# A change to a kernel

A Trainium2 kernel in raw Bass. Each change is traced through the code before it is run; then its result is given, and at the end why.

## The inputs

From the reference program:

~~~python
D_MODEL = 1024
BATCH = 1
SEQ = 512
DEPTH = 2
DEC_BATCH = 8
DEC_SEQ = 1
PAST_LEN = 2048
PAGE_SIZE = 128
N_A = DEPTH // 2
N_B = DEPTH - N_A
RWKV_HEAD = 64
RWKV_H = D_MODEL // RWKV_HEAD
DECAY_LORA = 64
AAA_LORA = 64
N_MIX = 6
GN_EPS = 64e-5
MLA_H = 8
QK_NOPE = 128
QK_ROPE = 64
V_HEAD = 128
Q_LORA = 384
KV_LORA = 256
ROPE_THETA = 10000.0
ATTN_SCALE = (QK_NOPE + QK_ROPE) ** -0.5
Q_BLOCK = 128
EPS = 1e-6
kernel_name = "yoco_rwkv7_mla_step"
_drawn_inputs = setup_inputs
def setup_inputs(seed: int = 0) -> dict:
    key = jax.random.key(seed)
    ks = iter(jax.random.split(key, 64))
    def nrm(shape, scale=1.0):
        return jax.random.normal(next(ks), shape, jnp.float32) * scale
    D = D_MODEL
    n_pages = PAST_LEN // PAGE_SIZE
    n_used = DEC_BATCH * n_pages
    n_phys = n_used + n_used // 4
    page_table = jax.random.permutation(next(ks), n_phys)[:n_used].reshape(DEC_BATCH, n_pages).astype(jnp.int32)
    H, K = RWKV_H, RWKV_HEAD
    return {
        "x_prompt": nrm((BATCH, SEQ, D)),
        "x_sample": nrm((DEC_BATCH, DEC_SEQ, D)),
        "c_prompt": nrm((BATCH, D)),
        "c_sample": nrm((DEC_BATCH, D)),
        "state_wkv": nrm((N_A, DEC_BATCH, H, K, K), 0.3),
        "state_shift": nrm((N_A, DEC_BATCH, D)),
        "cache_kv_latent": nrm((n_phys, PAGE_SIZE, KV_LORA)),
        "cache_k_rope": nrm((n_phys, PAGE_SIZE, QK_ROPE)),
        "page_table": page_table,
        "ada_w": nrm((DEPTH, D, 3 * D), 0.5 * D ** -0.5),
        "ada_b": nrm((DEPTH, 3 * D), 0.02),
        "norm_pre": 1.0 + nrm((DEPTH, D), 0.02),
        "norm_post": 1.0 + nrm((DEPTH, D), 0.02),
        "a_mu": jax.random.uniform(next(ks), (N_A, N_MIX, D), jnp.float32),
        "a_w_in": nrm((N_A, 4, D, D), D ** -0.5),
        "a_w0": -2.0 + nrm((N_A, D), 0.5),
        "a_w1": nrm((N_A, D, DECAY_LORA), D ** -0.5),
        "a_w2": nrm((N_A, DECAY_LORA, D), 0.5 * DECAY_LORA ** -0.5),
        "a_a0": nrm((N_A, D), 0.3),
        "a_a1": nrm((N_A, D, AAA_LORA), D ** -0.5),
        "a_a2": nrm((N_A, AAA_LORA, D), 0.5 * AAA_LORA ** -0.5),
        "a_k_k": 0.85 + nrm((N_A, D), 0.02),
        "a_k_a": 1.0 + nrm((N_A, D), 0.02),
        "a_r_k": nrm((N_A, H, K), 0.1),
        "a_gn_w": 1.0 + nrm((N_A, D), 0.02),
        "a_gn_b": nrm((N_A, D), 0.02),
        "a_w_out": nrm((N_A, D, D), D ** -0.5),
        "kv_ada_w": nrm((D, 2 * D), 0.5 * D ** -0.5),
        "kv_ada_b": nrm((2 * D,), 0.02),
        "kv_norm": 1.0 + nrm((D,), 0.02),
        "kv_w_a": nrm((D, KV_LORA + QK_ROPE), D ** -0.5),
        "kv_a_norm": 1.0 + nrm((KV_LORA,), 0.02),
        "kv_w_b": nrm((KV_LORA, MLA_H, QK_NOPE + V_HEAD), KV_LORA ** -0.5),
        "b_w_in": nrm((N_B, D, Q_LORA + MLA_H * V_HEAD), D ** -0.5),
        "b_q_norm": 1.0 + nrm((N_B, Q_LORA), 0.02),
        "b_w_q": nrm((N_B, Q_LORA, MLA_H, QK_NOPE + QK_ROPE), Q_LORA ** -0.5),
        "b_w_out": nrm((N_B, MLA_H * V_HEAD, D), (MLA_H * V_HEAD) ** -0.5),
    }
def setup_inputs(seed=0):
    import zlib
    import numpy as np
    out = dict(_drawn_inputs(seed))
    spreads = {}
    factors = {'norm_post': 4.63, 'a_gn_w': 6.062, 'a_gn_b': 6.429, 'kv_norm': 3.155, 'b_q_norm': 6.515}
    for name, (base, spread) in spreads.items():
        noise = np.random.default_rng([zlib.crc32(name.encode()), seed]).standard_normal(out[name].shape)
        drawn = base * np.exp(spread * noise) if base else spread * noise
        out[name] = __import__('jax').numpy.asarray(drawn.astype(out[name].dtype))
    for name, factor in factors.items():
        out[name] = (out[name] * factor).astype(out[name].dtype)
    return out
~~~

## The kernel

This version passes the check below. Parts that the changes do not touch are left out, as marked.

~~~python
from contextlib import ExitStack
import numpy as np
import concourse.bass as bass
from concourse import mybir
F32 = mybir.dt.float32
I32 = mybir.dt.int32
ALU = mybir.AluOpType
ACT = mybir.ActivationFunctionType
AX_X = mybir.AxisListType.X
P = 128
D = 1024
KT = D // P
T = 512
NS = 8
N = T + NS
HALF = N // 2
HD = 64
PAIRS = D // P
C = 64
NCH = T // C
TT = T // P
# ... lines 22 to 27 left out
H = 8
NOPE = 128
ROPE = 64
QL = 384
QT = QL // P
KVL = 256
ROPE_THETA = 10000.0
SCALE = float(NOPE + ROPE) ** -0.5
PAGE = 128
NPAGES = 16
PAST = NPAGES * PAGE
# ... lines 39 to 46 left out
M_SH0, M_SC0, M_G0, M_SH1, M_SC1, M_G1, M_SHK, M_SCK = (KT * i for i in range(8))
E05 = float(np.exp(np.float32(-0.5)))
ADA_FIRST = 4
# ... lines 50 to 56 stand in the diff
        def sb(name, shape, dt=F32):
            return ctx.enter_context(nc.sbuf_tensor(name, shape, dt))
        def sem(name):
            return ctx.enter_context(nc.semaphore(name))
        ring = sb("ring", [P, 3, 4096])
        R0 = sb("R0", [P, KT, N])
        R1 = sb("R1", [P, KT, N])
        R2 = sb("R2", [P, KT, N])
        XM = sb("XM", [P, 4, KT, N])
        vecs = sb("vecs", [P, NVEC, KT])
        ident = sb("ident", [P, P])
        ones = sb("ones", [P, P])
        cT = sb("cT", [P, KT, 1 + NS])
        adab = sb("adab", [P, MOD_TILES])
        mod = sb("mod", [P, MOD_TILES, 1 + NS])
        A0 = sb("A0", [P, KT, 1 + NS])
        decbuf = sb("decbuf", [P, 8, PAIRS, NS])
        arena = sb("arena", [P, ARENA])
        def cutter(flat, size):
            used = [0]
            def cut(n):
                a = flat[:, used[0]:used[0] + n]
                used[0] += n
                assert used[0] <= size, (used[0], size)
                return a
            return cut
# ... lines 83 to 124 left out
        pj = ctx.enter_context(nc.psum_tensor("pj", [P, 2, 2, 512], F32))
        bk = ctx.enter_context(nc.psum_tensor("bk", [P, 4, 512], F32))
# ... lines 127 to 140 left out
        QP = R2g[:, 0:4 * N].rearrange("p (i n) -> p i n", i=4)
# ... lines 142 to 145 left out
        cutB = cutter(arena, ARENA)
        shared = arena[:, 0:2 * N + 10 * ROPE + 4 * 384]
        cosT, sinT = cutB(N), cutB(N)
# ... lines 149 to 175 stand in the diff
        sa = cutD(HD)
        yd = cutD(HD)
# ... lines 178 to 180 left out
        orow = shared[0:NS, 1680:1680 + 512]
        laterow = shared[0:9, 2192:2192 + 512]
        R1g = R1[:, :, :].rearrange("p a b -> p (a b)")
        CKg = [R1g[:, 0:4096], ring[:, 1, :], ring[:, 0, :]]
        CRg = [ring[:, 2, i * 1024:(i + 1) * 1024] for i in range(3)]
        CK = [x.rearrange("p (t c) -> p t c", t=NPAGES) for x in CKg]
# ... lines 187 to 197 stand in the diff
        s_ada = [sem("ada_group_loaded0"), sem("ada_group_loaded1")]
        s_adl = [sem("ada_group_between_pairs0"), sem("ada_group_between_pairs1")]
# ... lines 200 to 268 left out
        s_acc = sem("squares_added")
# ... lines 270 to 273 left out
        s_cb = sem("second_half_constants_loaded")
# ... lines 275 to 278 left out
        s_kvn = sem("kv_tile_ready")
        s_kvt = sem("kv_tile_turned")
        s_kvs = sem("kv_tile_turned_stored")
# ... lines 282 to 290 left out
        s_bw = [sem("b_w_out_loaded0"), sem("b_w_out_loaded1")]
        s_sm = sem("attention_scores_done")
        s_sd1 = sem("attention_row_max")
        s_sa1 = sem("attention_exp_done")
        s_sd2 = sem("attention_rows_scaled")
        s_pt1 = sem("attention_rows_turned")
        s_pa1 = sem("attention_rows_turned_stored")
        s_po = sem("attention_output_done")
        s_pog = sem("attention_output_gated")
        s_kt = sem("cache_tiles_turned")
# ... lines 301 to 317 stand in the diff
        stream = [("ada", LATE), ("w_out", 0), ("w_out", 1), ("ada", LATE + 1), ("ada", LATE + 2), ("ada", LATE + 3),
                  ("b_w_in", 0), ("b_w_in", 1), ("b_w_in", 2), ("kv_w_a", 0), ("w_q", 0), ("w_q", 1), ("uk", 0)]
# ... lines 320 to 325 left out
        def late_rows(i):
            return pj[0:9, 1, 0, :] if i == 0 else bk[0:9, 0, :]
# ... lines 328 to 335 stand in the diff
                return s_wu, g - LATE + 1
            return {"w_out": (s_om, KT) if g else (s_ow, 1), "kv_w_a": (s_kvm, 5), "b_w_in": (s_bm, QT + 4 * g),
# ... lines 338 to 341 left out
            def mark(ins, s=None):
                s = own if s is None else s
                count[id(s)] = count.get(id(s), 0) + 1
                ins.then_inc(s, 1)
                return s, count[id(s)]
            def then(ins, s=None):
                eng.wait_ge(*mark(ins, s))
            return then, mark
        def store_state(sp, m):
            sp.wait_ge(s_Soa, m + 1)
            for h in range(2):
                sp.dma_start(o["wkv_p"][2 * m + h], Sout[h * HD:(h + 1) * HD, h * HD:(h + 1) * HD]).then_inc(s_Sst, 16)
        @block.sync
        def _(sp):
            for name, dst in (("cT", cT[:, :, :]), ("ident", ident[:, :]), ("ones", ones[:, :]),
                              ("vecs", vecs[:, :, :]), ("adab", adab[:, :])):
                sp.dma_start(dst, d[name]).then_inc(s_const, 16)
            for g in range(ADA_FIRST):
                if g == 1:
                    sp.dma_start(R0[:, :, :], d["xT"]).then_inc(s_x, 16)
                if g >= 2:
                    sp.wait_ge(s_ada_mm, g - 1)
                sp.dma_start(ring[:, g % 2, :], d["ada"][g]).then_inc(s_ada[g % 2], 16)
            def pair_weights(m):
                sp.dma_start(ring[:, m % 2, :], d["w_in"][m]).then_inc(s_pw[m % 2], 16)
                sp.dma_start(lora2[:, m % 2, :], d["lora2"][m]).then_inc(s_pw[m % 2], 16)
            def ada_group(j):
                sp.dma_start(ring[:, j % 2, :], d["ada"][ADA_FIRST + j]).then_inc(s_adl[j % 2], 16)
            def load(n):
                name, g = stream[n]
                src = d[name][g]
                sp.dma_start(ring[:, n % 3, 0:src.shape[1]], src).then_inc(s_w[n % 3], 16)
            for m in range(2):
                sp.wait_ge(s_ada_mm, ADA_FIRST - 1 + m)
                pair_weights(m)
            for m in range(PAIRS):
                if m == PAIRS - 1:
                    load(0)
                sp.wait_ge(s_pjm, NUSE * m + U_G + 1)
                ada_group(m)
                if m == PAIRS - 1:
                    sp.dma_start(Sd, d["Sd"]).then_inc(s_sd, 16)
                sp.wait_ge(s_ada_mm, ADA_FIRST + m + 1)
# ... lines 385 to 388 left out
                store_state(sp, m)
            sp.wait_ge(s_yT, PAIRS)
            sp.wait_ge(s_pp, 3 * PAIRS)
            sp.wait_ge(s_pa, 4 * PAIRS)
            sp.wait_ge(s_dq, 32)
            load(2)
            sp.dma_start(R0[:, :, :], d["xT"]).then_inc(s_xr, 16)
# ... lines 396 to 415 stand in the diff
            sp.wait_ge(s_y, 16 * KT // 2)
            sp.wait_ge(s_Sst, 32 * PAIRS)
            sp.wait_ge(s_store, 16)
            sp.wait_ge(s_dso, 16)
            sp.wait_ge(s_kvo, 160)
        @block.scalar
        def _(act):
# ... lines 423 to 425 left out
            for name, dst in (("scanm", scanm), ("maskM", maskM), ("lowm", lowm), ("lv1", lv1), ("lvm", lvm),
                              ("id64", id64), ("bones", bones)):
                act.dma_start(dst, d[name]).then_inc(s_mask, 16)
# ... lines 429 to 564 left out
            for hp in range(2):
                act.dma_start(dq[hp * HD:(hp + 1) * HD], dturn[0:HD, :, hp * HD:(hp + 1) * HD]).then_inc(s_dq, 16)
# ... lines 567 to 597 left out
            for hp in range(2):
                act.dma_start(ydt[0:HD, hp * HD:(hp + 1) * HD], yd[hp * HD:(hp + 1) * HD]).then_inc(s_ydm, 16)
# ... lines 600 to 620 left out
            for t in range(QT + KT):
                act.wait_ge(s_bm, t + 1)
                if t < QT:
                    mark(A(two(SQ[:, t, :]), pjs[t % 2], ACT.Square), s_nq)
                    mark(A(two(qa[:, t, :]), pjs[t % 2], ACT.Identity), s_ba)
                else:
                    g = GATE[:, t - QT, :]
                    then(A(two(g), pjs[t % 2], ACT.Exp, scale=-1.0))
                    then(A(g, g, ACT.Ln, bias=1.0))
                    mark(A(g, g, ACT.Exp, scale=-1.0), s_ba)
# ... lines 631 to 633 left out
            for t in range(5):
                n = P if t < TT else NS
                act.wait_ge(s_kvm, t + 1)
                then(A(rtmp[0:n, 0:KVL], bk[0:n, t % 2, 0:KVL], ACT.Square, accum_out=kss[0:n, 0:1]), s_kva)
                act.wait_ge(s_kvd, t + 1)
                then(A(kss[0:n, 1:2], kss[0:n, 1:2], ACT.Ln))
# ... lines 640 to 646 stand in the diff
            for t in range(H):
# ... lines 648 to 655 stand in the diff
                mark(A(KN[:, t, :], pj[:, t % 2, 0, :], ACT.Identity), s_ba)
            for t in range(2 * TT):
                act.wait_ge(s_bm, base + H + t + 1)
                mark(A(VN[:, t // 2, (t % 2) * 512:(t % 2) * 512 + 512], bk[:, t % 2, :], ACT.Identity), s_ba)
            act.wait_ge(s_bm, base + H + 2 * TT + 1)
            mark(A(qlat, bk[:, 2, 0:2 * H * NS].rearrange("p (a h s) -> p a h s", a=2, h=H), ACT.Identity), s_ba)
# ... lines 662 to 669 stand in the diff
                act.wait_ge(s_po, n)
                mark(A(PTb[:, 0:n % TT + 1, :], bk[:, 1, 0:w].rearrange("p (b q) -> p b q", q=P), ACT.Identity), s_pa1)
# ... lines 672 to 701 stand in the diff
            out_tile(1, SPL)
            out_rows_turned(1)
# ... lines 704 to 707 left out
        def _(pe):
            mm, tr = nc.tensor.matmul, nc.tensor.transpose
            pe.wait_ge(s_const, 80)
            def first_ada_turn(g):
# ... lines 712 to 714 left out
                for t in range(ADA_MT):
                    last = tr(bk[:, 2 + g % 2, 9 * t:9 * t + 9], arow[g % 2][:, t * P:(t + 1) * P], ident[0:9, 0:9])
# ... lines 717 to 804 left out
            def chunk_products(m, half):
# ... lines 806 to 813 left out
                for h in range(2):
                    r = slice(h * HD, (h + 1) * HD)
                    for u in range(4):
                        t, cp = 2 * half + u // 2, u % 2
                        ch = 2 * t + cp
                        for a, x in ((0, Bt), (1, Kt_)):
                            c0 = (u // 2) * 256 + a * P
# ... lines 821 to 899 left out
            def norm(m):
# ... lines 901 to 904 left out
                tr(bk[:, 3, 0:P], SS[0], ident[:, :]).then_inc(s_So, 1)
# ... lines 906 to 991 left out
            def out_weights(layer, g):
# ... lines 993 to 996 left out
                else:
                    w = WO[g]
                    pe.wait_ge(s_bw[g], 16)
# ... lines 1000 to 1038 left out
            tr(pj[:, 1, 1, 0:HD], ydt[0:HD, :], ident[0:HD, 0:HD]).then_inc(s_ydt, 1)
# ... lines 1040 to 1086 left out
            def kv_turn(t):
                c = P if t < TT else NS
                pe.wait_ge(s_kvn, t + 1)
                pe.wait_ge(s_kvs, t)
# ... lines 1091 to 1094 left out
            for t in range(5):
                c = P if t < TT else NS
                if t >= 2:
                    pe.wait_ge(s_kvn, t - 1)
# ... lines 1099 to 1106 left out
            for u in range(16):
# ... lines 1108 to 1115 left out
                elif u < 12:
                    pe.wait_ge(s_ba, B_PE)
                    pe.wait_ge(s_kvn, 5)
                    pe.wait_ge(s_kvs, 5)
# ... lines 1120 to 1132 left out
            for h in range(H):
                if h >= 2:
                    pe.wait_ge(s_ba, B_PE + h - 1)
                for a in range(2):
                    last = mm(pj[:, h % 2, 0, :], uk[:, a, h * P:(h + 1) * P], ckvT[:, a, 0:T], start=(a == 0), stop=(a == 1))
# ... lines 1138 to 1140 left out
            for t in range(2 * TT):
                if t >= 2:
                    pe.wait_ge(s_ba, B_PE + H + t - 1)
                for a in range(2):
                    last = mm(bk[:, t % 2, :], ckvT[:, a, (t // 2) * P:(t // 2 + 1) * P],
# ... lines 1146 to 1148 left out
            for a in range(2):
                for h in range(H):
                    c0 = (a * H + h) * NS
                    last = mm(bk[:, 2, c0:c0 + NS], ukT[:, h, a * P:(a + 1) * P], QN[:, h, T:N], start=True, stop=True)
# ... lines 1153 to 1169 stand in the diff
                pe.wait_ge(s_pa1, n + 1)
                if q == 0:
                    pe.wait_ge(s_pog, h)
                for b in range(q + 1):
                    last = mm(bk[:, 2, q * P:(q + 1) * P], VN[:, b, h * P:(h + 1) * P], PTb[:, b, :], start=(b == 0), stop=(b == q))
                last.then_inc(s_po, 1)
            def turn_cache(n):
                s, g = n // TT, n % TT
                v = s % 3
                if g == 0:
                    pe.wait_ge(s_ck[v], 32 * (s // 3 + 1))
                pe.wait_ge(s_kta, n)
                pe.wait_ge(s_ktd, n)
                for k in range(4):
# ... lines 1184 to 1259 stand in the diff
                              start=(a == 0), stop=(a == 1))
            last.then_inc(s_do, 1)
# ... lines 1262 to 1269 left out
        def _(pool):
            then, mark = counter(pool, s_pool)
            G = nc.gpsimd
            pool.wait_ge(s_const, 80)
            then(G.tensor_scalar(nw0, vecs[:, V_W0, :], -1.0, None, ALU.mult), s_zp)
# ... lines 1275 to 1286 left out
            for m in range(PAIRS):
# ... lines 1288 to 1300 left out
                for q, x in enumerate((rT, kmT, vT, kkT, bT, ecum, bon[v], gT[v])):
                    last = G.tensor_copy(decbuf[:, q, m, :], x[:, T:N])
# ... lines 1303 to 1305 left out
            bi = lambda q: dq[:, q, :].unsqueeze(1).to_broadcast([P, HD, HD])
            bj = lambda x: x.unsqueeze(2).to_broadcast([P, HD, HD])
            pool.wait_ge(s_dq, 32)
            mark(G.tensor_tensor(Wd2, bj(dq[:, 2, :]), bi(1), ALU.mult), s_dp)
            pool.wait_ge(s_dd, 1)
            mark(G.tensor_tensor(Sd, Sd, bi(5), ALU.mult), s_dp)
            def add_squares(layer):
                for t in range(1, KT):
# ... lines 1314 to 1319 stand in the diff
            def gather_latents(s_):
                G.indirect_dma_start(CKg[s_ % 3], None, d["cache_c"], rows_of(s_)).then_inc(s_ck[s_ % 3], 16)
            def gather_keys(s_):
                G.indirect_dma_start(CRg[s_ % 3], None, d["cache_r"], rows_of(s_)).then_inc(s_ck[s_ % 3], 16)
# ... lines 1324 to 1332 left out
            for s_ in range(3, NS):
                pool.wait_ge(s_dv, s_ - 2)
# ... lines 1335 to 1338 left out
        def _(dve):
# ... lines 1340 to 1582 left out
            for t in range(KT):
                dve.wait_ge(s_ba, QT + t + 1)
                then(V.tensor_tensor(two(GATE[:, t, :]), two(GATE[:, t, :]), pjs[(QT + t) % 2], ALU.mult), s_bd)
                if t == 0:
                    dve.wait_ge(s_na, n)
                    then(V.tensor_tensor(qa, qa, st.unsqueeze(1).to_broadcast([P, QT, N]), ALU.mult))
                    for k in range(QT):
                        last = V.tensor_scalar(qa[:, k, :], qa[:, k, :], qng[:, k:k + 1], None, ALU.mult)
# ... lines 1591 to 1597 stand in the diff
                dve.wait_ge(s_kva, t + 1)
                then(V.tensor_scalar(kss[0:c, 1:2], kss[0:c, 0:1], 1.0 / KVL, EPS, ALU.mult, ALU.add), s_kvd)
                mark(V.tensor_tensor(kvn[0:c, t, 256:320], ps[:, 256:320], cosN[0:c, t, :], ALU.mult))
                then(V.tensor_tensor(rt64[0:c], ps[:, 320:384], sinN[0:c, t, :], ALU.mult))
                then(V.tensor_tensor(kvn[0:c, t, 256:320], kvn[0:c, t, 256:320], rt64[0:c], ALU.add))
                mark(V.tensor_copy(kvn[0:c, t, 320:384], kvn[0:c, t, 256:320]))
                dve.wait_ge(s_kvr, t + 1)
                then(V.scalar_tensor_tensor(kvn[0:c, t, 0:KVL], ps[:, 0:KVL], kss[0:c, 1:2], kvg[0:c], ALU.mult, ALU.mult), s_kvn)
            for i in range(4):
                dve.wait_ge(s_bm, B_PE + 2 * i + 2)
                then(V.tensor_tensor(two(QP[:, i, :]), rope_slot(8 + 2 * i), two(cosT), ALU.mult))
                then(V.tensor_tensor(two(rtmp), rope_slot(9 + 2 * i), two(sinT), ALU.mult))
                then(V.tensor_tensor(QP[:, i, :], QP[:, i, :], rtmp, ALU.add), s_bd)
            def rows(n):
                w = (n % TT + 1) * P
                dve.wait_ge(s_sm, n + 1)
                dve.wait_ge(s_sa1, n)
                then(V.tensor_tensor(bk[:, 0, w - P:w], bk[:, 0, w - P:w], causal, ALU.add))
                then(V.tensor_reduce(mx[:, 0:1], bk[:, 0, 0:w], AX_X, ALU.max))
# ... lines 1617 to 1677 stand in the diff
            residual(1, M_G1, V_POST1)
def host_layout(i):
# ... lines 1680 to 1689 left out
    x = np.concatenate([i["x_prompt"][0], i["x_sample"][:, 0]], 0)
    r["xT"] = np.ascontiguousarray(x.T.reshape(KT, P, N).transpose(1, 0, 2))
    c = np.concatenate([i["c_prompt"], i["c_sample"]], 0)
# ... lines 1693 to 1724 left out
    r["uk"] = np.concatenate([uk.reshape(2, P, H * NOPE).transpose(1, 0, 2).reshape(P, -1),
                              uk.transpose(2, 1, 0).reshape(P, -1)], 1)[None]
    r["uv"] = np.ascontiguousarray(kvb[:, :, NOPE:].reshape(2, P, H * P).transpose(1, 0, 2))
    r["kvg"] = np.broadcast_to(i["kv_a_norm"], (P, KVL)).copy()
    r["qng"] = np.ascontiguousarray(i["b_q_norm"][0].reshape(QT, P).T)
    r["page_table"] = np.ascontiguousarray(np.repeat(i["page_table"].T, PAGE // 16, axis=0))
    r["cache_c"] = i["cache_kv_latent"].reshape(-1, NPAGES * KVL)
    r["cache_r"] = i["cache_k_rope"].reshape(-1, NPAGES * ROPE)
    inv = f(ROPE_THETA) ** (-np.arange(ROPE // 2, dtype=f) / f(ROPE // 2))
    pos = np.concatenate([np.arange(T), np.full(NS, PAST)]).astype(f)
    ang = pos[:, None] * inv[None, :]
    cs = np.concatenate([np.cos(ang), np.cos(ang)], 1).astype(f)
    sn = np.concatenate([-np.sin(ang), np.sin(ang)], 1).astype(f)
    r["cosT"], r["sinT"] = (np.concatenate([a.T, a.T], 0).copy() for a in (cs, sn))
    r["cosN"], r["sinN"] = (np.ascontiguousarray(np.concatenate([a, np.zeros((5 * P - N, ROPE), f)], 0)
# ... lines 1740 to 1745 stand in the diff
    r["maskM"] = np.concatenate([t > s, t >= s, t > s, t >= s], 1).astype(f)
    r["lowm"] = (t < s).astype(f)
    off = lambda a, b, m: (a // (2 * m) == b // (2 * m)) & (a % (2 * m) >= m) & (b % (2 * m) < m)
    r["lv1"] = np.stack([off(s, t, 1), off(t, s, 1)], 1).astype(f)
    r["lvm"] = np.stack([off(t, s, m) for m in LEVELS], 1).astype(f)
    r["id64"] = (s == t).astype(f)
    hb = np.arange(P) // HD
    r["bones"] = (hb[:, None] == hb[None, :]).astype(f)
    r["scanm"] = np.broadcast_to(np.where(np.arange(N) < T, np.arange(N) % C != 0, False).astype(f), (P, N)).copy()
    return r
OUTS = {"shift": (P, KT, 1 + NS), "wkv_p": (2 * PAIRS, HD, HD), "wkv_s": (P, HD, HD), "ckv": (N, KVL),
        "kpe": (N, ROPE), "y": (P, KT, N)}
# ... lines 1758 to 1773 left out
~~~

## The check

Each version is built for the chip and then run in the instruction-level simulator with its race detector on. The run must end, and the outputs must be finite and agree with the reference within bounds. A version can fail by a data race, a semaphore race, a deadlock, NaN or inf, wrong values, a read of memory that it has not written, or a refusal by the build. The simulator fills memory that was never written with NaN and refuses most reads of bytes that still belong to an earlier tile.

## Change 1, to the kernel above

~~~diff
--- before.py
+++ after.py
@@ -50,7 +50,8 @@
 ADA_PAIRS = PAIRS
 U_R, U_K, U_W, U_A, U_V, U_SS, U_G, U_TV, U_BO, U_TB = range(10)
 NUSE = 10
-ARENA = 9580
+ARENA = 10060
+G32 = 32
 def build(nc, d, o):
     ctx = ExitStack()
     with ctx:
@@ -149,27 +150,34 @@
         cosN, sinN = cutB(5 * ROPE).rearrange("p (t e) -> p t e", t=5), cutB(5 * ROPE).rearrange("p (t e) -> p t e", t=5)
         kvn = cutB(5 * 384).rearrange("p (t e) -> p t e", t=5)
         ckvT = cutB(2 * N).rearrange("p (a n) -> p a n", a=2)
-        kpeT = cutB(N)
+        kpeZ = cutB(2 * N).rearrange("p (e n) -> p e n", e=2)
         qa = cutB(QT * N).rearrange("p (a n) -> p a n", a=QT)
         kvg = cutB(KVL)
         qng = cutB(QT)
         st = cutB(N)
         kss = cutB(8)
         rtmp = cutB(N)
-        qlat = cutB(2 * H * NS).rearrange("p (a h s) -> p a h s", a=2, h=H)
         A1 = cutB(KT * 9).rearrange("p (k n) -> p k n", k=KT)
         rt64 = cutB(ROPE)
-        qpd = cutB(H * NS).rearrange("p (h s) -> p h s", h=H)
+        qz = cutB(2 * NS * H).rearrange("p (e h s) -> p e h s", e=2, h=H)
         olat = cutB(2 * H * NS).rearrange("p (a h s) -> p a h s", a=2, h=H)
+        dmask = cutB(NS * H)
+        PNs = [rtmp[:, 0:T], cutB(T)]
         causal = cutB(P)
         mx, nmx, den = cutB(4), cutB(4), cutB(4)
-        drow = shared[0:H, 0:PAST + 1]
-        dval = shared[0:H, PAST + 4:PAST + 4 + KVL]
-        dmx, dnm, dden, drc = (shared[0:H, PAST + 4 + KVL + i:PAST + 5 + KVL + i] for i in range(4))
-        prT = cutB((NPAGES + 1) * H).rearrange("p (g h) -> p g h", g=NPAGES + 1)
-        PN = rtmp[:, 0:T]
+        cutS = cutter(shared, 3216)
+        drow = cutS(512)
+        o4 = cutS(NS * KVL).rearrange("p (s c) -> p s c", s=NS)
+        prT = cutS(4 * P).rearrange("p (i q) -> p i q", i=4)
+        m4, den4 = cutS(NS), cutS(NS)
+        wrow = cutS(P)
+        cutK = cutter(kvg, KVL)
+        wsel = cutK(NS * H).rearrange("p (s h) -> p s h", s=NS)
+        gnew = cutK(NS * H).rearrange("p (s h) -> p s h", s=NS)
+        wnd = cutK(NS * H).rearrange("p (s h) -> p s h", s=NS)
+        ew = cutK(5 * H).rearrange("p (j h) -> p j h", j=5)
+        mtop, dtot, snew = cutK(H), cutK(H), cutK(H)
         PTb = st[:, 0:T].rearrange("p (b q) -> p b q", b=TT)
-        ckr = kvg
         cutD = cutter(qa.rearrange("p a n -> p (a n)"), QT * N)
         dturn = cutD(6 * P).rearrange("p (q j) -> p q j", q=6)
         dq = cutD(6 * HD).rearrange("p (q j) -> p q j", q=6)
@@ -187,11 +195,14 @@
         CR = [x.rearrange("p (t c) -> p t c", t=NPAGES) for x in CRg]
         qag = qa.rearrange("p a n -> p (a n)")
         KC = [x.rearrange("p (a k) -> p a k", a=2) for x in (ring[:, 2, 3072:4096], qag[:, 0:1024])]
-        KR = [decbuf[:, :, :, :].rearrange("p a b c -> p (a b c)")[0:ROPE], qag[0:ROPE, 1024:1536]]
+        decg = decbuf[:, :, :, :].rearrange("p a b c -> p (a b c)")
+        KR = [decg[:, 0:256], decg[:, 256:512]]
+        qlat = qag[:, 1024:1024 + 2 * NS * H].rearrange("p (a h s) -> p a h s", a=2, h=H)
         WO = [ring[:, 0, :], R1g[:, 0:4096]]
         ptab = sb("ptab", [P, NS], I32)
         pidx = sb("pidx", [P, NS], I32)
         prow = sb("prow", [P, 1])
+        sel = sb("sel", [P, 9])
         s_const = sem("constants_loaded")
         s_mask = sem("masks_loaded")
         s_x = sem("x_loaded")
@@ -301,17 +312,22 @@
         s_kta = sem("cache_tiles_turned_by_act")
         s_ktd = sem("cache_tiles_turned_by_dve")
         s_ds = sem("decode_scores_done")
-        s_dse = sem("decode_scores_stored")
         s_dsd = sem("decode_row_max")
         s_dsa = sem("decode_exp_done")
         s_dpt = sem("decode_weights_turned")
         s_dpa = sem("decode_weights_stored")
         s_dv = sem("decode_values_done")
         s_dvs = sem("decode_values_scaled")
-        s_dot = sem("decode_values_turned")
+        s_zq = sem("padded_queries_cleared")
+        s_cst = sem("combine_statistics_turned")
+        s_cd = sem("combine_differences_ready")
+        s_ce = sem("combine_exp_done")
+        s_cw = sem("combine_weights_ready")
+        s_cwt = sem("combine_weights_turned")
+        s_cws = sem("combine_weights_spread")
+        s_col = sem("combine_latents_done")
         s_dvd = sem("decode_latent_ready")
         s_qpd = sem("decode_q_rope_moved")
-        s_ckr = sem("decode_new_row_moved")
         s_do = sem("decode_output_done")
         s_y = sem("result_stored")
         LATE = ADA_FIRST + ADA_PAIRS
@@ -328,8 +344,6 @@
         def rope_slot(u):
             return pjs[u % 2] if (u - 8) // 2 % 2 == 0 else bk[:, 2 * (u % 2):2 * (u % 2) + 2, 0:HALF]
         NSTEP = TT * H
-        def scored(n):
-            return 5 * (n // TT) + n % TT + 1
         def used(n):
             name, g = stream[n]
             if name == "ada":
@@ -396,20 +410,17 @@
             for name, dst in (("cosT", cosT), ("sinT", sinT), ("cosN", cosN), ("sinN", sinN), ("kvg", kvg),
                               ("qng", qng), ("causal", causal)):
                 sp.dma_start(dst, d[name]).then_inc(s_cb, 16)
+            for name, dst in (("sel", sel[:, :]), ("dmask", dmask)):
+                sp.dma_start(dst, d[name]).then_inc(s_cb, 16)
             for n in range(3, len(stream)):
                 sp.wait_ge(*used(n - 3))
                 load(n)
                 if n == 3:
                     sp.wait_ge(s_dd, 4)
                     sp.dma_start(o["wkv_s"], Sd).then_inc(s_dso, 16)
-            sp.wait_ge(s_kvn, 5)
-            for n in range(NS):
-                if n >= 1:
-                    sp.wait_ge(s_dv, n)
-                sp.dma_start(ckr[0:1, :], kvn[n:n + 1, TT, 0:KVL]).then_inc(s_ckr, 16)
-                if n >= NS - 2:
-                    i = n - (NS - 2)
-                    sp.dma_start(WO[i], d["b_w_out"][i]).then_inc(s_bw[i], 16)
+            for i in range(2):
+                sp.wait_ge(s_dv, NS - 2 + i)
+                sp.dma_start(WO[i], d["b_w_out"][i]).then_inc(s_bw[i], 16)
             for k in range(0, KT, 2):
                 sp.wait_ge(s_res, KT + k + 2)
                 sp.dma_start(o["y"][:, k:k + 2, :], R0[:, k:k + 2, :]).then_inc(s_y, 16)
@@ -640,7 +651,8 @@
                 mark(A(kss[0:n, 1:2], kss[0:n, 1:2], ACT.Exp, scale=-0.5), s_kvr)
                 act.wait_ge(s_kvt, t + 1)
                 mark(A(ckvT[:, :, t * P:t * P + n], bk[:, 2, 0:2 * n].rearrange("p (a n) -> p a n", a=2), ACT.Identity))
-                mark(A(kpeT[:, t * P:t * P + n], bk[:, 2, 2 * n:3 * n], ACT.Identity), s_kvs)
+                mark(A(kpeZ[0:ROPE, 0, t * P:t * P + n], bk[0:ROPE, 2, 2 * n:3 * n], ACT.Identity))
+                mark(A(kpeZ[ROPE:P, 1, t * P:t * P + n], bk[ROPE:P, 2, 2 * n:3 * n], ACT.Identity), s_kvs)
                 act.wait_ge(s_kvn, t + 1)
                 act.dma_start(o["ckv"][t * P:t * P + n, :], kvn[0:n, t, 0:KVL]).then_inc(s_kvo, 16)
                 act.dma_start(o["kpe"][t * P:t * P + n, :], kvn[0:n, t, KVL:KVL + ROPE]).then_inc(s_kvo, 16)
@@ -648,8 +660,10 @@
                 act.wait_ge(s_bm, B_Q + t + 1)
                 mark(A(two(QN[:, t, :]), pjs[(B_Q + t) % 2], ACT.Identity), s_ba)
             act.wait_ge(s_bd, KT + 4)
+            act.wait_ge(s_zq, 1)
             for hp in range(2):
-                act.dma_start(qpd[0:ROPE, hp:H:2, :], QP[hp * ROPE:(hp + 1) * ROPE, :, T:N]).then_inc(s_qpd, 16)
+                for e in range(2):
+                    act.dma_start(qz[e * ROPE:(e + 1) * ROPE, e, hp:H:2, :], QP[hp * ROPE:(hp + 1) * ROPE, :, T:N]).then_inc(s_qpd, 16)
             base = B_K
             for t in range(H):
                 act.wait_ge(s_bm, base + t + 1)
@@ -662,8 +676,9 @@
             def row_exp(n):
                 w = (n % TT + 1) * P
                 act.wait_ge(s_sd1, n + 1)
-                act.wait_ge(s_pt1, n)
-                mark(A(PN[:, 0:w], bk[:, 0, 0:w], ACT.Exp, scale=SCALE, bias=nmx[:, 0:1], accum_out=den[:, 0:1]), s_sa1)
+                if n >= 2:
+                    act.wait_ge(s_pt1, n - 1)
+                mark(A(PNs[n % 2][:, 0:w], bk[:, 0, 0:w], ACT.Exp, scale=SCALE, bias=nmx[:, 0:1], accum_out=den[:, 0:1]), s_sa1)
             def rows_turned(n):
                 w = (n % TT + 1) * P
                 act.wait_ge(s_pt1, n + 1)
@@ -672,30 +687,32 @@
             def cache_turned(n):
                 act.wait_ge(s_kt, n + 1)
                 if n >= 2:
-                    act.wait_ge(s_ds, scored(n - 2))
+                    act.wait_ge(s_ds, n - 1)
                 mark(A(KC[n % 2], pj[:, 0, :, :], ACT.Identity), s_kta)
             def decode_exp(s):
                 act.wait_ge(s_dsd, s + 1)
-                mark(A(drow, drow, ACT.Exp, scale=SCALE, bias=dnm, accum_out=dden), s_dsa)
+                act.wait_ge(s_dpt, s)
+                mark(A(drow, pj[:, 1, 1, :], ACT.Exp, scale=SCALE, bias=nmx[:, 1:2], accum_out=den4[:, s:s + 1]), s_dsa)
             def weights_turned(s):
                 act.wait_ge(s_dpt, s + 1)
                 act.wait_ge(s_dv, s)
-                mark(A(prT[:, 0:NPAGES, :], bk[:, 3, 0:P].rearrange("p (g h) -> p g h", h=H), ACT.Identity))
-                mark(A(prT[0:1, NPAGES, :], bk[0:1, 3, P:P + H], ACT.Identity), s_dpa)
+                mark(A(prT, bk[:, 3, :].rearrange("p (i q) -> p i q", i=4), ACT.Identity), s_dpa)
             row_exp(0)
             for n in range(NSTEP):
                 s, g = n // TT, n % TT
-                cache_turned(n)
-                rows_turned(n)
+                if n + 1 < NSTEP:
+                    row_exp(n + 1)
                 if s >= 1 and g == 1:
                     decode_exp(s - 1)
-                if n + 1 < NSTEP:
-                    row_exp(n + 1)
                 if s >= 1 and g == 2:
                     weights_turned(s - 1)
+                rows_turned(n)
+                cache_turned(n)
             decode_exp(NS - 1)
+            weights_turned(NS - 1)
             out_tile(1, 0)
-            weights_turned(NS - 1)
+            act.wait_ge(s_cd, 1)
+            mark(A(ew[0:NS], ew[0:NS], ACT.Exp, scale=SCALE), s_ce)
             for t in range(1, SPL):
                 out_tile(1, t)
             out_rows(1)
@@ -1153,17 +1170,16 @@
             last.then_inc(s_bm, 1)
             def scores(n):
                 h, q = n // TT, n % TT
-                r = slice((h % 2) * ROPE, (h % 2 + 1) * ROPE)
                 w = (q + 1) * P
                 qs = slice(q * P, (q + 1) * P)
                 pe.wait_ge(s_sa1, n)
                 mm(bk[:, 0, 0:w], QN[:, h, qs], KN[:, h, 0:w], start=True, stop=False)
-                mm(bk[:, 0, 0:w], QP[r, h // 2, qs], kpeT[r, 0:w], start=False, stop=True).then_inc(s_sm, 1)
+                mm(bk[:, 0, 0:w], QP[:, h // 2, qs], kpeZ[:, h % 2, 0:w], start=False, stop=True).then_inc(s_sm, 1)
             def turn_rows(n):
                 pe.wait_ge(s_sd2, n + 1)
                 pe.wait_ge(s_pa1, n)
                 for b in range(n % TT + 1):
-                    last = tr(bk[:, 1, b * P:(b + 1) * P], PN[:, b * P:(b + 1) * P], ident[:, :])
+                    last = tr(bk[:, 1, b * P:(b + 1) * P], PNs[n % 2][:, b * P:(b + 1) * P], ident[:, :])
                 last.then_inc(s_pt1, 1)
             def row_values(n):
                 h, q = n // TT, n % TT
@@ -1184,76 +1200,89 @@
                     ks = slice(k * P, (k + 1) * P)
                     for a in range(2):
                         tr(pj[:, 0, a, ks], CK[v][:, 4 * g + k, a * P:(a + 1) * P], ident[:, :])
-                    last = tr(pj[0:ROPE, 1, 0, ks], CR[v][:, 4 * g + k, :], ident[:, :])
+                for k in range(2):
+                    c0 = (4 * g + 2 * k) * ROPE
+                    last = tr(pj[:, 1, 0, k * P:(k + 1) * P], CRg[v][:, c0:c0 + P], ident[:, :])
                 last.then_inc(s_kt, 1)
             def cache_scores(n):
                 s, g = n // TT, n % TT
                 pe.wait_ge(s_kta, n + 1)
                 pe.wait_ge(s_ktd, n + 1)
-                pe.wait_ge(s_dse, n)
-                out = pj[0:H, 1, 1, :]
-                mm(out, qlat[:, 0, :, s], KC[n % 2][:, 0, :], start=True, stop=False)
-                mm(out, qlat[:, 1, :, s], KC[n % 2][:, 1, :], start=False, stop=False)
-                mm(out, qpd[0:ROPE, :, s], KR[n % 2], start=False, stop=True).then_inc(s_ds, 1)
-                if g == TT - 1:
-                    out = bk[0:H, 3, 0:1]
-                    me = slice(T + s, T + s + 1)
-                    pe.wait_ge(s_dvs, s)
-                    mm(out, qlat[:, 0, :, s], ckvT[:, 0, me], start=True, stop=False)
-                    mm(out, qlat[:, 1, :, s], ckvT[:, 1, me], start=False, stop=False)
-                    mm(out, qpd[0:ROPE, :, s], kpeT[0:ROPE, me], start=False, stop=True).then_inc(s_ds, 1)
+                if g == 0:
+                    pe.wait_ge(s_dsa, s)
+                gs = slice(g * P, (g + 1) * P)
+                for a in range(3):
+                    for k in range(4):
+                        ks = slice(k * P, (k + 1) * P)
+                        out = pj[k * G32:k * G32 + H, 1, 1, gs]
+                        if a < 2:
+                            mm(out, qlat[:, a, :, s], KC[n % 2][:, a, ks], start=(a == 0), stop=False)
+                        else:
+                            last = mm(out, qz[:, k % 2, :, s], KR[n % 2][:, (k // 2) * P:(k // 2 + 1) * P], start=False, stop=True)
+                last.then_inc(s_ds, 1)
             def turn_weights(s):
                 pe.wait_ge(s_dsa, s + 1)
-                pe.wait_ge(s_dvd, s)
-                for g in range(NPAGES):
-                    tr(bk[:, 3, g * H:(g + 1) * H], drow[:, g * P:(g + 1) * P], ident[0:H, 0:H])
-                tr(bk[0:1, 3, P:P + H], drow[:, PAST:PAST + 1], ident[0:H, 0:H]).then_inc(s_dpt, 1)
+                pe.wait_ge(s_dvs, s)
+                for i in range(4):
+                    last = tr(bk[:, 3, i * P:(i + 1) * P], drow[:, i * P:(i + 1) * P], ident[:, :])
+                last.then_inc(s_dpt, 1)
             def decode_values(s):
                 v = s % 3
                 pe.wait_ge(s_dpa, s + 1)
-                pe.wait_ge(s_ckr, 16 * (s + 1))
-                out = bk[0:H, 3, 0:KVL]
-                for g in range(NPAGES):
-                    mm(out, prT[:, g, :], CK[v][:, g, :], start=(g == 0), stop=False)
-                mm(out, prT[0:1, NPAGES, :], ckr[0:1, :], start=False, stop=True).then_inc(s_dv, 1)
-            def turn_values(s):
-                pe.wait_ge(s_dvs, s + 1)
-                if s + 1 < NS:
-                    pe.wait_ge(s_dsd, s + 2)
+                for i in range(4):
+                    for j in range(4):
+                        q = slice(j * G32, j * G32 + H)
+                        last = mm(bk[q, 3, 0:KVL], prT[:, i, q], CK[v][:, 4 * i + j, :], start=(i == 0), stop=(i == 3))
+                last.then_inc(s_dv, 1)
+            def new_scores():
+                out = bk[0:NS, 0, 2 * P:2 * P + NS * H]
                 for a in range(2):
-                    last = tr(bk[:, 3, a * H:(a + 1) * H], dval[:, a * P:(a + 1) * P], ident[0:H, 0:H])
-                last.then_inc(s_dot, 1)
+                    mm(out, ckvT[:, a, T:N], qlat[:, a].rearrange("p h s -> p s h"), start=(a == 0), stop=False)
+                mm(out, kpeZ[:, 0, T:N], qz[:, 0].rearrange("p h s -> p s h"), start=False, stop=True)
+            def turn_statistics():
+                pe.wait_ge(s_dvs, NS)
+                new_scores()
+                tr(bk[0:NS, 1, 0:P], m4, ident[:, :])
+                tr(bk[0:NS, 1, P:2 * P], den4, ident[:, :]).then_inc(s_cst, 1)
+            def turn_combine():
+                pe.wait_ge(s_cw, 1)
+                tr(bk[:, 0, 0:NS], wrow[0:NS, :], ident[0:NS, 0:NS]).then_inc(s_cwt, 1)
+            def combine():
+                pe.wait_ge(s_cws, 1)
+                for a in range(2):
+                    c = slice(a * P, (a + 1) * P)
+                    mm(bk[:, 1 + a, 0:NS * H], kvn[0:NS, TT, c], wnd[0:NS], start=True, stop=False)
+                    for s in range(NS):
+                        last = mm(bk[:, 1 + a, s * H:(s + 1) * H], o4[:, s, c], wsel[:, s, :], start=False, stop=(s == NS - 1))
+                last.then_inc(s_col, 1)
             pe.wait_ge(s_ba, B_L + 1 - 8)
-            pe.wait_ge(s_qpd, 32)
+            pe.wait_ge(s_qpd, 64)
             scores(0)
             for n in range(NSTEP):
                 s, g = n // TT, n % TT
-                turn_cache(n)
-                turn_rows(n)
                 if n + 1 < NSTEP:
                     scores(n + 1)
+                if n >= 1:
+                    cache_scores(n - 1)
                 if s >= 1 and g == 2:
                     turn_weights(s - 1)
-                    row_values(n)
-                if n >= 1:
-                    cache_scores(n - 1)
-                if s >= 2 and g == 1:
-                    turn_values(s - 2)
+                turn_rows(n)
+                turn_cache(n)
                 if s >= 1 and g == 3:
                     decode_values(s - 1)
-                if s == 0 or g != 2:
-                    row_values(n)
+                row_values(n)
             cache_scores(NSTEP - 1)
             pe.wait_ge(s_pog, H)
             out_tile(1, 0, OG)
-            turn_values(NS - 2)
             turn_weights(NS - 1)
+            decode_values(NS - 1)
             out_tile(1, 1, OG)
-            decode_values(NS - 1)
+            turn_statistics()
             out_tile(1, 2, OG)
-            turn_values(NS - 1)
+            turn_combine()
+            combine()
             out_tile(1, 3, OG)
-            pe.wait_ge(s_dvd, NS)
+            pe.wait_ge(s_dvd, 2)
             for h in range(H):
                 for a in range(2):
                     last = mm(bk[:, 3, P + h * NS:P + (h + 1) * NS], UV[:, a, h * P:(h + 1) * P], olat[:, a, h, :],
@@ -1314,6 +1343,9 @@
                     pool.wait_ge(s_nq, (NQ_O, NQ_O1)[layer] + t + 1 + (t > SPL))
                     then(G.tensor_tensor(SQ[:, 0, 0:T], SQ[:, 0, 0:T], SQ[:, t, 0:T], ALU.add), s_acc)
             add_squares(0)
+            then(G.memset(kpeZ[ROPE:P, 0, :], 0.0))
+            then(G.memset(kpeZ[0:ROPE, 1, :], 0.0))
+            then(G.memset(qz, 0.0), s_zq)
             pool.wait_ge(s_pidx, 1)
             def rows_of(s_):
                 return bass.IndirectOffsetOnAxis(ap=pidx[:, s_:s_ + 1], axis=0)
@@ -1591,7 +1623,7 @@
                         if k < QT - 1:
                             mark(last)
                     then(last, s_qn)
-            dve.wait_ge(s_cb, 112)
+            dve.wait_ge(s_cb, 144)
             for t in range(5):
                 c = P if t < TT else NS
                 ps = bk[0:c, t % 2, :]
@@ -1617,61 +1649,67 @@
                 then(V.tensor_scalar(nmx[:, 0:1], mx[:, 0:1], -SCALE, None, ALU.mult), s_sd1)
                 dve.wait_ge(s_sa1, n + 1)
                 then(V.reciprocal(mx[:, 1:2], den[:, 0:1]))
-                then(V.tensor_scalar(PN[:, 0:w], PN[:, 0:w], mx[:, 1:2], None, ALU.mult), s_sd2)
+                then(V.tensor_scalar(PNs[n % 2][:, 0:w], PNs[n % 2][:, 0:w], mx[:, 1:2], None, ALU.mult), s_sd2)
             def gate_head(h):
                 dve.wait_ge(s_po, TT * (h + 1))
                 then(V.tensor_tensor(OG[:, h, 0:T], bk[:, 2, :], GATE[:, h, 0:T], ALU.mult), s_pog)
             def cache_turned(n):
                 dve.wait_ge(s_kt, n + 1)
                 if n >= 2:
-                    dve.wait_ge(s_ds, scored(n - 2))
-                mark(V.tensor_copy(KR[n % 2], pj[0:ROPE, 1, 0, :]), s_ktd)
-            def scores_stored(n):
-                s, g = n // TT, n % TT
-                dve.wait_ge(s_ds, scored(n))
-                if g == 0:
-                    dve.wait_ge(s_dpt, s)
-                mark(V.tensor_copy(drow[:, g * 512:(g + 1) * 512], pj[0:H, 1, 1, :]), s_dse)
+                    dve.wait_ge(s_ds, n - 1)
+                mark(V.tensor_copy(KR[n % 2], pj[:, 1, 0, 0:256]), s_ktd)
             def decode_max(s):
-                dve.wait_ge(s_ds, 5 * s + 5)
-                then(V.tensor_copy(drow[:, PAST:PAST + 1], bk[0:H, 3, 0:1]))
-                dve.wait_ge(s_dse, TT * (s + 1))
-                then(V.tensor_reduce(dmx, drow, AX_X, ALU.max))
-                then(V.tensor_scalar(dnm, dmx, -SCALE, None, ALU.mult), s_dsd)
-            def scale_values(s):
+                dve.wait_ge(s_ds, 4 * s + 4)
+                then(V.tensor_reduce(m4[:, s:s + 1], pj[:, 1, 1, :], AX_X, ALU.max))
+                dve.wait_ge(s_dsa, s)
+                then(V.tensor_scalar(nmx[:, 1:2], m4[:, s:s + 1], -SCALE, None, ALU.mult), s_dsd)
+            def values_stored(s):
                 dve.wait_ge(s_dv, s + 1)
-                dve.wait_ge(s_dot, s)
-                then(V.reciprocal(drc, dden))
-                then(V.tensor_scalar(dval, bk[0:H, 3, 0:KVL], drc, None, ALU.mult), s_dvs)
-            def decode_latent(s):
-                dve.wait_ge(s_dot, s + 1)
-                then(V.tensor_copy(olat[:, :, :, s], bk[:, 3, 0:2 * H].rearrange("p (a h) -> p a h", a=2)), s_dvd)
+                mark(V.tensor_copy(o4[:, s, :], bk[:, 3, 0:KVL]), s_dvs)
+            def combine_weights():
+                dve.wait_ge(s_cst, 1)
+                swap_ = lambda x: x.rearrange("p s h -> p h s")
+                then(V.tensor_tensor(gnew[0:NS], bk[0:NS, 0, 2 * P:2 * P + NS * H].rearrange("p (s h) -> p s h", s=NS),
+                                     dmask[0:NS, :].rearrange("p (s h) -> p s h", s=NS), ALU.mult))
+                then(V.tensor_reduce(snew[0:NS], swap_(gnew[0:NS]), AX_X, ALU.add))
+                mt = bk[0:NS, 1, 0:P].rearrange("p (j x) -> p j x", j=4)[:, :, 0:H]
+                dt_ = bk[0:NS, 1, P:2 * P].rearrange("p (j x) -> p j x", j=4)[:, :, 0:H]
+                then(V.tensor_reduce(mtop[0:NS], swap_(mt), AX_X, ALU.max))
+                then(V.tensor_tensor(mtop[0:NS], mtop[0:NS], snew[0:NS], ALU.max))
+                then(V.tensor_tensor(ew[0:NS, 0:4, :], mt, mtop[0:NS].unsqueeze(1).to_broadcast([NS, 4, H]), ALU.subtract))
+                then(V.tensor_tensor(ew[0:NS, 4, :], snew[0:NS], mtop[0:NS], ALU.subtract), s_cd)
+                dve.wait_ge(s_ce, 1)
+                then(V.tensor_tensor(gnew[0:NS, 0:4, :], ew[0:NS, 0:4, :], dt_, ALU.mult))
+                then(V.tensor_copy(gnew[0:NS, 4, :], ew[0:NS, 4, :]))
+                then(V.tensor_reduce(dtot[0:NS], swap_(gnew[0:NS, 0:5, :]), AX_X, ALU.add))
+                then(V.reciprocal(dtot[0:NS], dtot[0:NS]))
+                then(V.tensor_tensor(ew[0:NS], ew[0:NS], dtot[0:NS].unsqueeze(1).to_broadcast([NS, 5, H]), ALU.mult))
+                then(V.tensor_copy(wrow[0:NS].rearrange("p (j x) -> p j x", j=4)[:, :, 0:H], ew[0:NS, 0:4, :]))
+                then(V.tensor_tensor(wnd[0:NS], dmask[0:NS, :].rearrange("p (s h) -> p s h", s=NS),
+                                     ew[0:NS, 4, :].unsqueeze(1).to_broadcast([NS, NS, H]), ALU.mult), s_cw)
+                dve.wait_ge(s_cwt, 1)
+                then(V.tensor_tensor(wsel, bk[:, 0, 0:NS].unsqueeze(2).to_broadcast([P, NS, H]),
+                                     sel[:, 0:H].unsqueeze(1).to_broadcast([P, NS, H]), ALU.mult), s_cws)
             dve.wait_ge(s_kvo, 160)
+            then(V.memset(wrow[0:NS], 0.0))
             rows(0)
             for n in range(NSTEP):
                 s, g = n // TT, n % TT
+                if n + 1 < NSTEP:
+                    rows(n + 1)
                 if s >= 1 and g == 0:
                     gate_head(s - 1)
+                    decode_max(s - 1)
                 cache_turned(n)
-                if s >= 2 and g == 0:
-                    scale_values(s - 2)
-                if g == 2:
-                    scores_stored(n - 2)
-                if n + 1 < NSTEP:
-                    rows(n + 1)
-                if n >= 1 and g != 1:
-                    scores_stored(n - 1)
-                if s >= 1 and g == 0:
-                    decode_max(s - 1)
-                if s >= 2 and g == 1:
-                    decode_latent(s - 2)
+                if s >= 1 and g == 3:
+                    values_stored(s - 1)
             gate_head(H - 1)
-            scale_values(NS - 2)
-            scores_stored(NSTEP - 1)
             decode_max(NS - 1)
-            decode_latent(NS - 2)
-            scale_values(NS - 1)
-            decode_latent(NS - 1)
+            values_stored(NS - 1)
+            combine_weights()
+            dve.wait_ge(s_col, 1)
+            for a in range(2):
+                mark(V.tensor_copy(olat[:, a], bk[:, 1 + a, 0:NS * H].rearrange("p (s h) -> p h s", s=NS)), s_dvd)
             dve.wait_ge(s_do, 1)
             then(V.tensor_tensor(OG[:, :, T:N], bk[:, 3, P:P + H * NS].rearrange("p (h s) -> p h s", h=H),
                                  GATE[:, :, T:N], ALU.mult), s_pog)
@@ -1740,6 +1778,8 @@
                             .reshape(5, P, ROPE).transpose(1, 0, 2)) for a in (cs, sn))
     r["causal"] = np.where(np.arange(P)[None, :] <= np.arange(P)[:, None], 0, NEG).astype(f)
     r["prow"] = (np.arange(P) % 8).astype(f)[:, None]
+    r["sel"] = (np.arange(P)[:, None] % G32 == np.arange(9)[None, :]).astype(f)
+    r["dmask"] = np.concatenate([np.kron(np.eye(NS), np.ones((1, H))), np.zeros((P - NS, NS * H))], 0).astype(f)
     r["ident"] = np.eye(P, dtype=f)
     r["ones"] = np.ones((P, P), f)
     s, t = np.meshgrid(np.arange(P) % C, np.arange(C), indexing="ij")
~~~

### Trace

1. Hunks in order.
- ARENA goes 9580 to 10060; G32 = 32.
- Cuts: kpeT becomes kpeZ [P,2,N]; qlat moves to qag columns 1024:1152; qpd becomes qz [P,2,H,NS]; new dmask and a second PN. `shared` is recut into drow, o4, prT, m4, den4, wrow; kvg is recut into wsel, gnew, wnd, ew, mtop, dtot, snew.
- KR becomes two [P,256] halves of decbuf; sel is a new tensor. The s_dse, s_dot, s_ckr semaphores go; s_zq, s_cst, s_cd, s_ce, s_cw, s_cwt, s_cws, s_col come. `scored` goes.
- SP: two more loads on s_cb, no new-row moves, WO waits on s_dv.
- ACT: kpeZ halves, four qz DMAs, PNs, exp straight from pj[:,1,1], one prT copy, combine exp.
- PE: padded scores, paired rope turns, four-quadrant scores and values, new combine, loop reordered.
- Pool: three memsets. DVE: decode_max, values_stored, combine_weights, loop reordered. Host: sel, dmask.

2. Arena sum: 520+520+320+320+1920 = 3600; ckvT 4640; kpeZ 5680; qa 7240; kvg 7496; qng 7499; st 8019; kss 8027; rtmp 8547; A1 8619; rt64 8683; qz 8811; olat 8939; dmask 9003; PN 9515; causal 9643; three fours 9655. That is under 10060. cutS: 512+2048+512+16+128 = 3216, exact. cutK: 3*64+40+24 = 256, exact.

3. SBUF words: ring 12288, R0-R2 12480, XM 16640, ident and ones 256, cT 72, adab 64, mod 576, A0 72, decbuf 512, arena 10060, small ones 26: 53046, or 212184 bytes. The limit is about 208 KiB, about 212,800 bytes. That leaves about 600 bytes for vecs, 32 bytes per vector, so about 19 vectors. NVEC is in an omitted line; about 18 vectors are visible by input name. No overflow is shown, but the total cannot be closed.

4. Does the recut of `shared` destroy kvn rows still needed? kvn tile TT starts at 1680+4*384 = 3216, just outside. Tiles 0 to 3 are read by the output DMAs, and DVE waits `s_kvo, 160` before `V.memset(wrow...)`. ACT's first drow write follows s_dsd, hence that wait. orow (1680:2192) lies in o4, but the decode rows of OG need s_do, issued after combine on PE. The order holds.

5. Is qlat in qa safe? ACT writes it after `base + H + 2 * TT + 1` on s_bm, later than every w_q product reading qa. KC[1] stops at 1024. Closed.

6. Zero padding: Pool clears kpeZ[64:128,0], kpeZ[0:64,1] and qz, the last with s_zq. ACT waits s_zq before four DMAs, 64 in total, and PE waits `s_qpd, 64`. ACT writes the other kpeZ halves from the same partitions of the turned tile, since columns 320:384 duplicate 256:320. `QP[:, h // 2]` against `kpeZ[:, h % 2]` picks the right head half. The bytes are fully written.

7. Cache indices. At g, k the rope turn takes columns (4g+2k)*64, width 128: tile 4g+2k on partitions 0:64, the next on 64:128. The score of k uses qz half k%2 and KR block k//2: tile 4g+k. It lands at partitions 32k:32k+8, columns g*128. After turn_weights, prT[:, i, 32j+h] belongs to tile 4i+j, which matches `CK[v][:, 4 * i + j, :]`. Output starts 0/32/64/96 are legal column tiles.

8. Do the interleaved starts clear each other's sums? The Trainium skill's PSUM page says first_mm clears bits per bank and 32-partition quadrant. For a = 0, k = 0..3 each start is in its own quadrant; g's start follows the finished group g-1, whose data stays. decode_values likewise starts once per quadrant at i = 0. In combine the first product starts all 64 columns and the rest add. No lost sum.

9. Does reading 128 partitions of pj[:,1,1,:] meet unwritten words? cache_scores writes only 8 partitions of each quadrant. `pjs` covers columns 0:260 on all partitions; whether columns 260:512 of partitions 8:32 were ever written rests on omitted lines. Layer 0's 512-column out tiles probably rotate over the pj banks. With finite stale data, the row maximum keeps exp at most 1 and those rows are never selected. NaN there could fail the check. This stays open, the main risk.

10. o4 copies all partitions of bk[:,3,0:256]; turn_weights wrote all 128 there. sel is 1 only at p%32 = h, so other rows get weight zero times a finite value.

11. Softmax rows: row_exp(2) waits s_pt1 1, turn_rows(0), before rewriting PNs[0]. den is rewritten only after s_sd1 n+2, past DVE's reciprocal. scores(n+1) waits s_sa1 n+1 before rewriting bank 0.

12. Loop start. PE n=0: scores(1), turn_rows(0), turn_cache(0), row_values(0). ACT: row_exp(1), rows_turned(0), cache_turned(0). DVE: rows(1), cache_turned(0). Each wait is fed by an earlier item.

13. Middle. n=4: DVE rows(5), gate_head(0) on s_po 4, decode_max(0) on s_ds 4, from cache_scores(3), issued after scores(5). n=5: cache_scores(4) waits s_dsa 1; ACT runs row_exp(6) then decode_exp(0), and row_exp(6) needs scores(6), already issued. n=6: turn_weights(0), weights_turned(0). n=7: decode_values(0) with s_dpa 1, values_stored(0). turn_cache(12) needs the gather freed by s_dv 1 at n=7. No cycle.

14. Bank reuse: pj[:,1,1] is rewritten at g=0 only after s_dsa s, which follows DVE's maximum. Bank 3 is rewritten after s_dvs s, and values follow s_dpa. KC and KR wait s_ds n-1, the scores of n-2.

15. Tail. PE: out_tile 0, turn_weights(7), decode_values(7), out_tile 1, statistics, out_tile 2, turn_combine, combine. ACT does weights_turned(7) before out_tile 0, then waits s_cd, fed by statistics. s_cw needs s_ce, after that. WO[0] waits s_dv 6 (ring 0 last held s=5); WO[1] waits 7 (R1 held s=6). out_tile's banks are omitted; combine uses 0, 1, 2 after s_pog 8, s_pa1 32 and s_dvs 8.

16. Combine values: new_scores' diagonal by dmask gives snew; exp(SCALE*(m_j - mtop))*den_j plus the new term is the total; o4 is unnormalised, so weight ew/total is right. wnd places the new row per sample. Each DVE op has at most one PSUM tensor input. Three-dimensional moving operands against flat outputs have equal counts; the Trainium skill does not say what the builder checks.

17. dturn and dq shift by 520 columns with qa; whether a first-layer buffer is live there lies in omitted lines.

18. No fault follows from printed lines. The riskiest access is the full-partition read of pj[:,1,1,:], ordered by `s_ds, 4 * s + 4` and `s_dsa`, its contents only probably initialised. Behind it are the moved qa overlay and the space margin. The forecast is a pass.

Verdict before the run: it passes the check (chance of passing: 70 in 100).

### Result

The version passed the check. It also gave the right result on a Trainium2 chip.

## Why change 1 passed

A near version failed with a data race:

~~~text
RaceCondition: Serialization hazard (Pool instruction with Q7 core 0 writing SBUF partitions 64-79 then Pool instruction with Q7 core 4 writing SBUF partitions 64-79): the earlier instruction is Pool instruction #125 and engine Pool is only synchronized with Pool instructions through #124 when the current instruction issues; two Q7 cores both reading, or both writing, the same 16 SBUF partitions at the same time can corrupt data and hang the Pool engine (seen on trn2 hardware). Make the Pool engine wait for the earlier instruction's completion before it issues the current one.
Earlier instruction:
[cut]
~~~

From that version to this one:

~~~diff
--- before.py
+++ after.py
@@ -1344,6 +1344,6 @@
                     then(G.tensor_tensor(SQ[:, 0, 0:T], SQ[:, 0, 0:T], SQ[:, t, 0:T], ALU.add), s_acc)
             add_squares(0)
-            mark(G.memset(kpeZ[ROPE:P, 0, :], 0.0))
-            mark(G.memset(kpeZ[0:ROPE, 1, :], 0.0))
+            then(G.memset(kpeZ[ROPE:P, 0, :], 0.0))
+            then(G.memset(kpeZ[0:ROPE, 1, :], 0.0))
             then(G.memset(qz, 0.0), s_zq)
             pool.wait_ge(s_pidx, 1)
~~~

The easiest place to break was Pool's clearing of the padding. `G.memset(kpeZ[ROPE:P, 0, :], 0.0)` starts at partition 64. Q7 cores count from the operand's start partition, so core 0 writes 64-79. `G.memset(qz, 0.0)` starts at 0 and spans 128 partitions, so core 4 writes 64-79. The message gives the rule: two cores both reading, or both writing, the same 16 partitions can corrupt data and hang Pool, so Pool must wait for the earlier instruction's completion.

The GPSIMD page agrees that consecutive Pool instructions are no barrier between cores. Different bytes do not help, because the rule concerns partitions.

`then` is `eng.wait_ge(*mark(ins, s))`: it waits for the instruction just issued. The near version used `mark` on both kpeZ memsets, which increments but never waits. Its message names #125, with Pool synchronized only through #124. The likely pair is the partition-64 memset and the `qz` memset. The middle memset covers only partitions 0-63, so its cores 0 to 3 never reach 64-79.

Here the `then` on the first memset closes that pair. Both waits also put the kpeZ clears before the `qz` clear is issued, so `s_zq` implies all three.

The trace in hindsight. The forecast was right. Step 6 came nearest to the deciding place: it listed the three memsets, `s_zq` and the count of 64, but never asked which Q7 core writes which partitions, nor named the `then` waits. The Pool hazard was therefore not examined. Step 9 guessed about stale words in `pj[:, 1, 1, :]`; steps 3, 15 and 17 leaned on left-out lines for NVEC, the banks of out_tile and the shifted qa overlay. The pass settles these for the simulator: the build had room, no unwritten word was read, and no overlay raced. It also settles step 16's doubt whether the builder accepts the rearranged moving operands. The chip run gave the right result.

To carry over. When a change adds Pool compute instructions whose operands start at different partitions, map each one's cores from its own start partition.
